# A change to a kernel

A Trainium2 kernel in raw Bass. Each change is traced through the code before it is run; then its result is given, and at the end why.

## The inputs

From the reference program:

~~~python
D_MODEL = 1024
BATCH = 1
SEQ = 256
DEPTH = 1
MEM_LEN = 256
EPS = 1e-6
S5_WIDTH = 512
S5_GROUP = 16
S5_GROUPS = S5_WIDTH // S5_GROUP
S5_STATE = 64
SGU_WIDTH = 1024
SGU_HEADS = 8
SGU_HEAD_DIM = SGU_WIDTH // SGU_HEADS
CHUNK = 128
XATTN_HEADS = 4
XATTN_HEAD_DIM = D_MODEL // XATTN_HEADS
D_FF = ((8 * D_MODEL // 3 + 255) // 256) * 256
OFF_U = S5_WIDTH
OFF_V = OFF_U + SGU_WIDTH
OFF_GA = OFF_V + SGU_WIDTH
OFF_GB = OFF_GA + D_MODEL
IN_COLS = OFF_GB + D_MODEL
DEPTH_2 = 2
GRID_W = 64
CTX_LEN = 256
HEAD_DIM = 64
BRANCH_WIDTH = D_MODEL // 2
FOURIER_GROUP_DIM = 64
FOURIER_GROUPS = BRANCH_WIDTH // FOURIER_GROUP_DIM
CONV_WIDTH = BRANCH_WIDTH
CONV_KERNEL = 31
GQA_Q_HEADS = BRANCH_WIDTH // HEAD_DIM
GQA_GROUP = 4
GQA_KV_HEADS = GQA_Q_HEADS // GQA_GROUP
DIFF_QK_DIM = HEAD_DIM
DIFF_V_DIM = 2 * HEAD_DIM
DIFF_HEADS = BRANCH_WIDTH // DIFF_V_DIM
N_BRANCH = 4
FFN_HIDDEN = -(-8 * D_MODEL // (3 * 256)) * 256
ROPE_BASE = 10000.0
Q_BLOCK = 128
LN_EPS = 1e-5
def setup_inputs(seed=0):
    out = dict(first_inputs(seed))
    for name, value in second_inputs(seed + 1).items():
        if name != "x":
            out[name + "_2"] = value
    return out
def setup_inputs(seed=0):
    import zlib
    import numpy as np
    out = dict(_drawn_inputs(seed))
    spreads = {}
    factors = {'mix_norm_g': 4.762,
     's5_lam_re': 8.0,
     's5_lam_im': 3.506,
     's5_log_step': 3.547,
     's5_b_re': 4.925,
     's5_b_im': 4.935,
     's5_c_re': 4.946,
     's5_c_im': 4.872,
     'sgu_ln_g': 8.0,
     'sgu_ln_b': 8.0,
     'sgu_bias': 7.574,
     'xattn_norm_g': 8.0,
     'mem_norm_g': 8.0,
     'ffn_norm_g': 3.892,
     'norm_mix_2': 8.0,
     'conv_b_2': 8.0,
     'conv_ln_g_2': 8.0,
     'conv_ln_b_2': 8.0,
     'q_norm_2': 8.0,
     'k_norm_2': 8.0,
     'lam_q1_2': 4.222,
     'lam_k1_2': 3.076,
     'lam_q2_2': 3.802,
     'lam_k2_2': 5.47,
     'diff_norm_2': 8.0,
     'norm_ffn_2': 6.851,
     'final_norm_2': 2.904}
    for name, (base, spread) in spreads.items():
        noise = np.random.default_rng([zlib.crc32(name.encode()), seed]).standard_normal(out[name].shape)
        drawn = base * np.exp(spread * noise) if base else spread * noise
        out[name] = __import__('jax').numpy.asarray(drawn.astype(out[name].dtype))
    for name, factor in factors.items():
        out[name] = (out[name] * factor).astype(out[name].dtype)
    return out
~~~

## The kernel

This version passes the check below. Parts that the changes do not touch are left out, as marked.

~~~python
from contextlib import ExitStack
import concourse.bass as bass
from concourse import mybir
import numpy as np
F32 = mybir.dt.float32
F32R = mybir.dt.float32r
ALU = mybir.AluOpType
ACT = mybir.ActivationFunctionType
AX = mybir.AxisListType
P = 128
T = 256
D = 1024
DC = D // P
HALF = 512
HC = HALF // P
F = 2816
FC = F // P
# ... lines 18 to 24 left out
HEAD = 64
# ... lines 26 to 36 left out
    at = 0
# ... lines 38 to 58 left out
BANKS = {"proj0": ((0, 1), (2, 3)), "gate1": ((0,), (1,), (2,), (0,)), "proj1": ((1, 2), (0, 1)),
# ... lines 60 to 66 left out
    at, uses = 0, [0] * 4
# ... lines 68 to 95 left out
DENSE_AT = {x: i for i, x in enumerate([x for x in EARLY if x[0] != "ada"])}
# ... lines 97 to 114 left out
def build(nc, t, out, consts):
    ctx = ExitStack()
    with ctx:
        def sb(name, shape, dt=F32):
            return ctx.enter_context(nc.sbuf_tensor(name, shape, dt))
        def sem(name):
            return ctx.enter_context(nc.semaphore(name))
# ... lines 122 to 137 left out
        behind_n = sb("behind_n", [P, 208])
        over = ExitStack()
        with over:
            hx = over.enter_context(nc.sbuf_tensor("hx", [P, DC, T], F32))
            hc = over.enter_context(nc.sbuf_tensor("hc", [P, DC, T], F32))
# ... lines 143 to 146 left out
        with over:
            kv = over.enter_context(nc.sbuf_tensor("kv", [P, 5632], F32))
# ... lines 149 to 151 left out
        rope = sb("rope", [P, 2, T])
# ... lines 153 to 157 left out
        swap = sb("swap", [P, P])
        dup = sb("dup", [P, 2, P])
# ... lines 160 to 171 left out
        soft = sb("soft", [P, 4, 4])
        q_scale = behind_n[:, 0:16].rearrange("p (a h) -> p a h", a=2)
# ... lines 174 to 179 stand in the diff
            hid_rest = over.enter_context(nc.sbuf_tensor("hid_rest", [P, FC, T], F32R))
        over = ExitStack()
        with over:
            b_high = over.enter_context(nc.sbuf_tensor("b_high", [P, HC, T], F32R))
            again = ExitStack()
            with again:
                b_sq = again.enter_context(nc.sbuf_tensor("b_sq", [P, HC, T], F32))
            b_rest = over.enter_context(nc.sbuf_tensor("b_rest", [P, HC, T], F32R))
            again = ExitStack()
            with again:
                work = again.enter_context(nc.sbuf_tensor("work", [P, 9216], F32))
# ... lines 191 to 199 left out
        acc = work[:, 2176:3200].rearrange("p (c t) -> p c t", c=HC)
        qk = work[:, 3200:4480].rearrange("p (c t) -> p c t", c=HC + 1)
        dq = work[:, 4480:5504].rearrange("p (c t) -> p c t", c=HC)
        t1 = work[:, 5504:6784].rearrange("p (c t) -> p c t", c=HC + 1)
        t2 = work[:, 6784:8064].rearrange("p (c t) -> p c t", c=HC + 1)
        oT = work[:, 8064:9088].rearrange("p (c t) -> p c t", c=HC)
# ... lines 206 to 221 left out
        kdup = kv[:, 0:1024].rearrange("p (h t) -> p h t", h=2)
        vrow = kv[:, 1024:1536].rearrange("p (a n) -> p a n", a=4)
        kdT = kv[:, 1536:3584].rearrange("p (h t) -> p h t", h=HC)
# ... lines 225 to 231 left out
        def kind_of(key):
            return key if key == "mem" else key[2:]
# ... lines 234 to 262 left out
        L = ctx.enter_context(nc.psum_tensor("L", [P, 4, 512], F32))
        M = ctx.enter_context(nc.psum_tensor("M", [P, 4, 512], F32))
# ... lines 265 to 268 left out
        high_ready, rest_ready, unit_done = sem("high_ready"), sem("rest_ready"), sem("unit_done")
# ... lines 270 to 276 left out
        x_out, s5_cblk, s5_add, ln_centred = sem("x_out"), sem("s5_cblk"), sem("s5_add"), sem("ln_centred")
        mid_in = [sem(f"mid_in{i}") for i in range(2)]
        fill_in = [sem(f"fill_in{i}") for i in range(2)]
        mid_done, fill_done, late_rows_in = sem("mid_done"), sem("fill_done"), sem("late_rows_in")
        bank_free = [sem(f"bank_free{i}") for i in range(4)]
        consts_in, params_in = sem("consts_in"), sem("params_in")
        sgu_in, dft_in, lam_in = sem("sgu_in"), sem("dft_in"), sem("lam_in")
        flats_set, dve_step, act_step, pool_step = sem("flats_set"), sem("dve_step"), sem("act_step"), sem("pool_step")
        turned, turned_out = sem("turned"), sem("turned_out")
        sq_ready, sum_ready, ms_ready, root_ready, scaled, n_high_ready, n_ready = [
            sem(x) for x in ("sq_ready", "sum_ready", "ms_ready", "root_ready", "scaled", "n_high_ready", "n_ready")]
        ada_row, ada_rows_in, mod_ready = sem("ada_row"), sem("ada_rows_in"), sem("mod_ready")
        silu_ready = sem("silu_ready")
        s5_act_in, s5_act, s5_coef_rows, s5_coef, s5_blk, s5_tab = [
            sem(x) for x in ("s5_act_in", "s5_act", "s5_coef_rows", "s5_coef", "s5_blk", "s5_tab")]
        s5_bt, s5_bu, s5_rot, s5_scan, s5_w, s5_y, s5_yout, xa_ready = [
            sem(x) for x in ("s5_bt", "s5_bu", "s5_rot", "s5_scan", "s5_w", "s5_y", "s5_yout", "xa_ready")]
        gelu_y, branch_ready, glu_sig, merged = [
            sem(x) for x in ("gelu_y", "branch_ready", "glu_sig", "merged")]
        ln_sum, ln_sq, ln_root, ln_ready, sgu_mm, sgu_out, m_split = [
            sem(x) for x in ("ln_sum", "ln_sq", "ln_root", "ln_ready", "sgu_mm", "sgu_out", "m_split")]
        h_ready, q_ready, k_ready, v_ready, scores, neg_max, expd, probs, probs_T, probs_T_high, attended, o_ready = [
            sem(x) for x in ("h_ready", "q_ready", "k_ready", "v_ready", "scores", "neg_max", "expd", "probs",
                             "probs_T", "probs_T_high", "attended", "o_ready")]
        probs_T_rest, op_high, op_rest = sem("probs_T_rest"), sem("op_high"), sem("op_rest")
        up_act, hid_ready = sem("up_act"), sem("hid_ready")
# ... lines 303 to 313 stand in the diff
        block = ctx.enter_context(nc.Block())
        def col(name, c, n=1):
# ... lines 316 to 329 left out
        def split_high(act, u):
# ... lines 331 to 335 left out
            nc.scalar.activation(w_high[:, u.first % 4, :], raw[:, u.first % 4, :], ACT.Copy).then_inc(high_ready, 1)
# ... lines 337 to 348 left out
        PASSES = (("c0", 0, 1), ("x0", 0, 0), ("c1", 1, 1), ("x1", 1, 0))
        NORM_H = [1, 2, 3, 4, 5, 6, 8, 7, 10, 9, 11, 12, 13]
        NORM_OF = {"c0": 4, "x0": 7, "c1": 9, "x1": 10}
        FFN_NORM = {"": 3, "c0": 6, "x0": 8, "x1": 11}
# ... lines 353 to 355 left out
        NORMS_BEHIND = {"mem": (3, 4, 5), "c0gqa": (6, 7), "x0gqa": (8, 9, 10), "x1gqa": (11,)}
        NEXT_NORM = {"": 4, "c0": 7, "x0": 9}
# ... lines 358 to 363 stand in the diff
        NREADY = {k: DC * i for i, k in enumerate((2, 3, 4, 6, 7, 8, 9, 10, 11))}
        NHIGH, NHIGH_EVENTS = {}, {}
        count = 0
        for x in ("yb", "merged", 2, "o_mem", 3, 4, "c0", 6, 7, "x0", 8, 9, 10, "x1", 11):
# ... lines 368 to 376 left out
        def evacuated(eng, name):
            for b in range(4):
                eng.wait_ge(bank_free[b], after(name, b))
# ... lines 380 to 391 left out
        def ended_at(key, i):
            return [(name, k) for name, k, q in quarters_at(key, i) if q == 3]
        TASKS = {}
        def _tasks():
            g = group = head = 0
            for key, heads, maps in [("mem", MEM_HEADS, 1)] + [(p + k, h, n) for p in ("c0", "x0", "x1")
                                                              for k, h, n in (("diff", DIFF_HEADS, 2), ("gqa", 8, 1))]:
                tasks = []
                for h in range(heads):
                    for qt in range(2):
                        for mp in range(maps):
                            tasks.append(dict(g=g, group=group, head=head, h=h, qt=qt, map=mp,
                                              whole=mp == maps - 1, end=mp == maps - 1 and qt == 1))
# ... lines 405 to 432 left out
        def split_of(key, what, h):
            kind, like = kind_of(key), operand(key, what, h)
            n, w, (home, at) = h // SHARE[kind][what], WORDS[kind][what], STORE[kind][what]
            other = hx_r if key[0] == "c" else hc_r
# ... lines 437 to 479 left out
        def _(sp):
# ... lines 481 to 575 left out
            for p, l in (("c0", 0), ("x0", 0), ("c1", 1), ("x1", 1)):
# ... lines 577 to 589 left out
                other = (hx if p == "c0" else hc)[:, :, :].rearrange("p a t -> p (a t)")
# ... lines 591 to 603 left out
        def _(pool):
            n = [0]
            def link(ins):
                n[0] += 1
                ins.then_inc(pool_step, 1)
                pool.wait_ge(pool_step, n[0])
# ... lines 610 to 633 left out
            def make_table(b):
# ... lines 635 to 652 left out
                pool.sem_inc(s5_tab, 1)
# ... lines 654 to 660 left out
                nc.gpsimd.tensor_tensor(m[:, 0, :], m[:, 0, :], m[:, 1, :], ALU.add).then_inc(sq_added, 1)
            pool.wait_ge(ada_row, 4)
            rows_to_columns(pool, 3, late_rows_in)
# ... lines 664 to 670 stand in the diff
                        high, rest = split_of(key, what, h)
                        pool.wait_ge(op_high, done)
                        nc.gpsimd.tensor_tensor(rest, src, high.bitcast(F32), ALU.subtract).then_inc(op_rest, 1)
# ... lines 674 to 679 left out
        def _(pe):
            mm = nc.tensor.matmul
# ... lines 682 to 736 left out
            def whole_units(name, k0, before={}):
                for k in range(k0, COUNT[name]):
                    if k in before:
                        before[k]()
                    for q in range(4):
                        quarter_unit(name, k, q)
            def cols_linear(name, before={}, chunk=None, start=0, xh=n_high, xr=n_rest):
                def one(u, j, k):
                    if isinstance(j, int) and j in before:
                        before[j]()
                    if chunk is not None and u.first == FIRST[name]:
                        first_unit(u, k, name, chunk, xh, xr)
                    else:
                        cols_unit(u, k, name, xh, xr)
                each_unit(pe, name, one, start)
# ... lines 752 to 897 left out
            def early_cols(x, acts, chunk=None):
                w, bank = early_begin(x)
# ... lines 900 to 910 left out
            def early_rows(x, acts):
                w, bank = early_begin(x)
# ... lines 913 to 975 left out
            def turn_blocks(q, i0):
                for k in range(4):
                    i, nblk = (4 * q + k) // 8, (4 * q + k) % 8
                    if i0 == "b":
                        src = bblk[:, i, 4 * nblk:4 * nblk + 4, :, :].rearrange("p n g c -> p (n g c)")
                    else:
                        src = cblk[:, i, nblk, :, :].rearrange("p g k -> p (g k)")
# ... lines 983 to 1078 left out
            def turn_modulation(l, bank):
# ... lines 1080 to 1082 left out
                nc.tensor.transpose(M[:, bank, 0:96], ada_rows[0:96, l, :], ident[0:96, 0:96]).then_inc(mod_turned, 1)
            cols_linear("mem_o", before={1: lambda: turn_modulation(0, 2), 2: lambda: pe.wait_ge(ada_row, ADA_GROUPS)}, chunk=split_chunk(2))
            pe.wait_ge(mod_ready, 1)
            rows_m = m[:, :, :].rearrange("p a t -> p (a t)").rearrange("p (a n) -> p a n", a=2)
            def feed_forward(pre):
# ... lines 1088 to 1094 left out
                before = {0: lambda: pe.wait_ge(hid_ready, all_hid - 1), FC // 2 - 1: lambda: pe.wait_ge(hid_ready, all_hid)}
# ... lines 1096 to 1099 left out
            for num, (p, l, s) in enumerate(PASSES):
                own = 0 if s == 0 else 2
                full = p != "c1"
                nf = FULL_OF.get(p)
                rx = ROPE_OF.get(p)
                first_chunk = normed_chunk(NORM_OF[p])
# ... lines 1106 to 1113 stand in the diff
                    ins.then_inc(four1, 1)
                def fourier_tokens():
                    pe.wait_ge(dft_in, 16 * (nf + 1))
                    pe.wait_ge(four1c, 4 * (nf + 1))
                    for c in range(HC):
                        for i, (a, k) in enumerate(((0, 0), (0, 1), (1, 0), (1, 1))):
                            ins = mm(M[:, c // 2, c % 2 * T:(c % 2 + 1) * T], y1[:, c, a, k * P:(k + 1) * P], dft256[:, k, a, :],
                                     start=i == 0, stop=i == 3)
                    ins.then_inc(four2, 1)
                def q_sums():
                    evacuated(pe, p + "q")
                    pe.wait_ge(four1c, 4 * (nf + 1))
                    for qt in range(2):
                        for c in range(HC):
                            ins = mm(M[:, 3, 8 * qt + 2 * c:8 * qt + 2 * c + 2], dq[:, c, qt * P:(qt + 1) * P], pair_ones[:, 0:P:HEAD],
                                     start=True, stop=True)
                    ins.then_inc(qn_sum, 1)
                def turn_v():
# ... lines 1132 to 1181 stand in the diff
                    fourier_heads()
# ... lines 1183 to 1190 stand in the diff
                else:
                    cols_linear(p + "kv", chunk=first_chunk)
                    cols_linear(p + "dk", before={1: lambda: (norm(10), turn_v())})
                    rows_linear(p + "dv", before={1: square_sums})
                    continue
                def conv_sums(k, src):
                    pe.wait_ge(conv_st, 2 * nf + k)
                    if k == 2:
                        head_read(1)
                    for c in range(HC):
                        ins = mm(M[:, 3, T:2 * T], ones[:, :], src[:, c, :], start=c == 0, stop=c == HC - 1)
                    ins.then_inc(conv_stc, 1)
                def head_read(k):
                    pe.wait_ge(o_ready, NHEADS[p + "diff"] - DIFF_HEADS + k)
                def head_sums(c):
                    pe.wait_ge(on_sq, 4 * nf + c + 2)
                    head_read(4 if c else 3)
# ... lines 1208 to 1233 stand in the diff
                whole_units(p + "gate2", 2)
                whole_units(p + "proj2", 0)
                cols_linear(p + "out", chunk=split_chunk(3 + nf))
# ... lines 1237 to 1246 left out
        def _(act):
            A = nc.scalar.activation
            def linear(name, one, beside={}, start=0):
                def step(u, j, k):
                    ahead_high(act, u, UNITS)
                    if one is not None:
                        act.wait_ge(unit_done, u.count(1))
                        ins = one(j, k, u)
                        if ins is not None:
                            ins.then_inc(bank_free[k % 4], 1)
                    if isinstance(j, int) and j in beside:
                        beside[j]()
                each_unit(act, name, step, start)
            def out_to(name, dst, func=ACT.Copy, scale=1.0, beside={}, start=0):
                linear(name, lambda j, k, u: A(dst[:, 2 * j:2 * j + 2, :].rearrange("p a t -> p (a t)"), L[:, k % 4, :], func,
                                               scale=scale), beside, start)
# ... lines 1263 to 1299 left out
            def gate_out(name, k):
# ... lines 1301 to 1303 left out
                bank = BANKS[name[2:]][k][0] if at else k
                A(gate[:, 2 * k:2 * k + 2, :].rearrange("p a t -> p (a t)"), L[:, bank, :], ACT.Tanh,
                  scale=0.5).then_inc(bank_free[bank], 1)
            def unit_ended(name, k, more=True):
                if name[2:6] == "gate":
                    gate_out(name, k)
                if more:
                    ahead_high(act, Unit(FIRST[name] + k + 1), UNITS)
            def attention(key, beside={}, ahead=None):
# ... lines 1313 to 1315 left out
                def split(at, only=None):
                    for what, h, x, _ in SPLITS[key, at]:
# ... lines 1318 to 1323 left out
                        src = operand(key, what, h)
                        A(split_of(key, what, h)[0], src, ACT.Copy).then_inc(op_high, 1)
# ... lines 1326 to 1335 left out
                def turned_high(x):
                    act.wait_ge(probs_T, x["group"] + 1)
                    if x["qt"] == 0 and x["head"]:
                        act.wait_ge(attended, x["head"])
                    A(th[:, 0:nk // P, x["qt"] * P:(x["qt"] + 1) * P],
                      turned_bank[x["group"] % 2][:, 0:nk].rearrange("p (c q) -> p c q", q=P), ACT.Copy).then_inc(probs_T_high, 1)
# ... lines 1342 to 1346 left out
                if kind_of(key) == "diff":
                    ahead_high(act, Unit(FIRST[fill_units(key)[0][0]]), UNITS)
                for i, x in enumerate(tasks):
# ... lines 1350 to 1364 stand in the diff
            act.dma_start(rows[:, 0, :], s5rows("s5_lam_re")).then_inc(rows_in, 16)
            act.dma_start(rows[:, 1, :], s5rows("s5_lam_im")).then_inc(rows_in, 16)
            def rows_of(ap):
                return ap.rearrange("l (r k) -> (l r) k", k=P) if len(ap.shape) == 2 else ap.rearrange("(r k) -> r k", k=P)
            at = 0
            for name in COLS:
                src = rows_of(t[name])
                act.dma_start(par[at:at + src.shape[0], 0:P], src).then_inc(params_in, 16)
# ... lines 1373 to 1408 left out
            def early(x):
# ... lines 1410 to 1417 left out
                bank = L[:, DENSE_AT[x] % 2, :]
# ... lines 1419 to 1422 left out
                if name == "mem_v":
                    dst, src = mem_v[:, :, k * T:(k + 1) * T], bank.rearrange("p (a n) -> p a n", a=2)
                else:
                    to = {"xa": xaT, "zu": zu, "mem_k": mem_kT}[name]
                    dst, src = to[:, 2 * k:2 * k + 2, :].rearrange("p a t -> p (a t)"), bank
# ... lines 1428 to 1464 left out
            A(sgu_wt.rearrange("p h t -> p (h t)"), M[:, 2:4, :].rearrange("p a n -> p (a n)"), ACT.Copy).then_inc(sgu_w_out, 1)
            act.wait_ge(s5_yout, 8)
            A(yT, yT, ACT.Gelu_apprx_tanh).then_inc(gelu_y, 1)
            act.wait_ge(gelu_y, 1)
            A(b_high[:, :, :], yT, ACT.Copy).then_inc(glu_sig, 1)
# ... lines 1470 to 1477 stand in the diff
                early(x)
            split_high(act, Unit(1))
# ... lines 1480 to 1482 left out
            A(n_high[:, :, :], n_x[:, :, :], ACT.Copy).then_inc(n_again_high, 1)
            def glu_out(j, k, u):
                for b in range(2):
                    A(ln_square[:, 512 * b:512 * (b + 1)], L[:, b, :], ACT.Sigmoid).then_inc(bank_free[b], 1)
            linear("glu", glu_out)
            act.wait_ge(glu_sig, 2)
            A(b_high[:, :, :], yT, ACT.Copy).then_inc(glu_sig, 1)
# ... lines 1490 to 1558 left out
            shift_of = {NORM_OF[p]: (lambda c, l=l, s=s: mod[:, l, s * 48 + c:s * 48 + c + 1]) for p, l, s in PASSES}
            feed_forward("", hx, lambda c: flat[:, 0:1])
            for num, (p, l, s) in enumerate(PASSES):
                h = hc if s else hx
# ... lines 1563 to 1572 stand in the diff
                def q_roots():
                    act.wait_ge(qn_sum, nf + 1)
                    A(q_scale[:, :, :].rearrange("p a h -> p (a h)"), M[:, 3, 0:16], ACT.Sqrt, scale=1.0 / HEAD, bias=flat[:, 2:3]).then_inc(qn_root, 1)
                if p == "c0":
                    act.wait_ge(late_rows_in, 16 * 8 * 3)
                    act.dma_start(rope[:, :, :], consts["rope"].rearrange("p (a t) -> p a t", a=2)).then_inc(consts_in, 16)
                if full:
                    act.dma_start(dft256, consts["dft256"].rearrange("p (s l k) -> p s l k", s=2, l=2)).then_inc(dft_in, 16)
                    conv_mid = conv_in[:, :, PAD:PAD + T]
                    act.wait_ge(conv_a, 2 * nf + 1)
# ... lines 1583 to 1589 stand in the diff
                    act.wait_ge(conv_a, 2 * nf + 2)
                    for c in range(HC):
                        A(y1[:, c, :, :].rearrange("p a k -> p (a k)"), M[:, c, :], ACT.Copy).then_inc(four1c, 1)
                def kv_out(j, k, u):
                    A(qk[:, HC, :], L[:, k, 0:T], ACT.Copy)
                    return A(oT[:, 0, :], L[:, k, T:2 * T], ACT.Copy)
                linear(p + "kv", kv_out, {0: q_roots if full else lambda: squares_of(10, hx)})
                def fourier_out():
                    act.wait_ge(four2, nf + 1)
                    for b in range(2):
                        A(b_high[:, 2 * b:2 * b + 2, :].rearrange("p a t -> p (a t)"), M[:, b, :], ACT.Copy).then_inc(z_ready, 1)
                def squares():
                    evacuated(act, p + "kv")
                    A(t2[:, HC, :], qk[:, HC, :], ACT.Square).then_inc(qk_sq, 1)
                def roots():
                    act.wait_ge(qk_ms, num + 1)
                    A(t2[:, HC, :], t2[:, HC, :], ACT.Sqrt).then_inc(qk_root, 1)
# ... lines 1607 to 1630 left out
                def conv_silu():
                    act.wait_ge(conv_n, 3 * nf + 3)
                    multiplied(act, p + "proj0")
                    for c in range(HC):
                        A(acc[:, c, :], acc[:, c, :], ACT.Silu, bias=col("conv_ln_b_2", 4 * l + c)).then_inc(conv_sig, 1)
                    act.wait_ge(conv_sig, 4 * (nf + 1))
                    A(b_high[:, :, :], acc, ACT.Copy).then_inc(z_ready, 1)
                def head_square(c):
                    act.wait_ge(o_ready, NHEADS[p + "diff"] - 3 + c)
                    act.wait_ge(branch_ready, 2 + 4 * nf + 2)
                    A(acc[:, c, :], oT[:, c, :], ACT.Square).then_inc(on_sq, 1)
                def head_roots():
                    act.wait_ge(on_ms, 2 * nf + 2)
                    A(dq, dq, ACT.Sqrt).then_inc(on_root, 1)
                def heads_high():
                    act.wait_ge(q_ready, nf + 1)
                    multiplied(act, p + "proj1")
                    A(b_high[:, :, :], oT, ACT.Copy).then_inc(z_ready, 1)
                act.wait_ge(merged, 8 + 16 * nf)
                out_to(p + "gate0", gate, ACT.Tanh, scale=0.5)
                linear(p + "proj0", None)
                act.wait_ge(v_ready, num + 1)
                if rx is not None:
                    act.wait_ge(d_rot, 4 * rx + 4)
# ... lines 1655 to 1663 stand in the diff
                A(b_high[:, :, :], og, ACT.Copy).then_inc(z_ready, 1)
                unit_ended(p + "gate2", 2)
                unit_ended(p + "gate2", 3)
                unit_ended(p + "proj2", 0)
                unit_ended(p + "proj2", 1, more=False)
# ... lines 1669 to 1679 left out
        def _(dve):
            V = nc.vector
            n = [0]
            def link(ins):
                n[0] += 1
                ins.then_inc(dve_step, 1)
                dve.wait_ge(dve_step, n[0])
            def linear(name, one=None, beside={}, start=0, until={}):
                def step(u, j, k):
                    ahead_rest(dve, u, UNITS)
                    if isinstance(j, int) and j in until:
                        until[j]()
                    if one is not None:
                        dve.wait_ge(unit_done, u.count(1))
                        one(j, k, u)
                    if isinstance(j, int) and j in beside:
                        beside[j]()
                each_unit(dve, name, step, start)
# ... lines 1698 to 1759 left out
            def unit_ended(name, k, more=True):
                if name[2:6] == "proj":
                    merge_unit(name, k)
                if more:
                    ahead_rest(dve, Unit(FIRST[name] + k + 1), UNITS)
# ... lines 1765 to 1787 left out
            def attention(key, out_of, negl=None, beside={}, ahead=None):
# ... lines 1789 to 1791 left out
                def negative_max(x):
                    dve.wait_ge(scores, x["g"] + 1)
                    top = V.tensor_reduce(soft[:, x["g"] % 4, 0:1], score_bank[x["g"] % 2][:, 0:nk], AX.X, ALU.max, negate=True)
                    if kind_of(key) == "gqa":
                        link(top)
                        V.tensor_tensor(soft[:, x["g"] % 4, 1:2], soft[:, x["g"] % 4, 0:1], q_scale[:, x["qt"], x["h"]:x["h"] + 1],
                                        ALU.mult).then_inc(neg_max, 1)
                    else:
                        top.then_inc(neg_max, 1)
# ... lines 1801 to 1813 left out
                def turned_rest(x):
                    dve.wait_ge(probs_T_high, x["group"] + 1)
                    at = slice(x["qt"] * P, (x["qt"] + 1) * P)
                    V.tensor_tensor(tr[:, 0:nk // P, at], turned_bank[x["group"] % 2][:, 0:nk].rearrange("p (c q) -> p c q", q=P),
                                    th[:, 0:nk // P, at].bitcast(F32), ALU.subtract).then_inc(probs_T_rest, 1)
# ... lines 1819 to 1821 left out
                if ahead is None:
                    negative_max(tasks[0])
                    negative_max(tasks[1])
                else:
                    ahead(lambda: (negative_max(tasks[0]), negative_max(tasks[1])))
                for i, x in enumerate(tasks):
# ... lines 1828 to 1850 stand in the diff
                ins.then_inc(dve_step, 1)
            dve.wait_ge(rows_in, 16 * 3)
# ... lines 1853 to 2067 left out
            def feed_forward(pre, h, gain, shift, out_gain):
# ... lines 2069 to 2112 left out
                else:
                    p_ = [x for x in PASSES if NORM_OF[x[0]] == next_][0]
                    g_, s_ = mix_gain(*p_[1:]), mix_shift(*p_[1:])
                    src = hc if p_[2] else hx
# ... lines 2117 to 2134 left out
            for num, (p, l, s) in enumerate(PASSES):
                h = hc if s else hx
                own, kk = (2, T) if s else (0, 0)
                full, nf, rx = p != "c1", FULL_OF.get(p), ROPE_OF.get(p)
# ... lines 2139 to 2146 left out
                def k_normed():
                    dve.wait_ge(qk_root, num + 1)
                    link(V.reciprocal(t2[:, HC, :], t2[:, HC, :]))
                    V.scalar_tensor_tensor(qk[:, HC, :], qk[:, HC, :], cols2[:, 4 + l:5 + l], t2[:, HC, :], ALU.mult, ALU.mult).then_inc(qk_n, 1)
                def q_scales():
                    dve.wait_ge(qn_root, nf + 1)
                    link(V.reciprocal(q_scale[:, :, :], q_scale[:, :, :]))
# ... lines 2154 to 2160 left out
                def taps(k0, n_):
                    with dve.Fori(k0, k0 + n_) as k:
                        for c in range(DVE_CHUNKS):
                            dve.wait_ge(conv_step, CONV_STEPS * nf + HC + DVE_CHUNKS * (k - 2) + c + 1)
                            V.scalar_tensor_tensor(acc[:, c, :], conv_in[:, c, bass.ds(k, T)], tapc[:, l, bass.ds(4 * k + c, 1)], acc[:, c, :],
                                                   ALU.mult, ALU.add).then_inc(conv_step, 1)
# ... lines 2167 to 2169 left out
                def fourier_split():
                    dve.wait_ge(z_ready, 5 * nf + 2)
# ... lines 2172 to 2194 stand in the diff
                    link(V.tensor_tensor(acc, acc, rstd[:, :].unsqueeze(1).to_broadcast((P, HC, T)), ALU.add))
                    dve.sem_inc(conv_n, 1)
# ... lines 2197 to 2221 left out
                V.tensor_tensor(mid, mid, t1[:, 0:HC, :], ALU.mult).then_inc(conv_a, 1)
                dve.wait_ge(conv_a, 2 * nf + 2)
                for c in range(HC):
                    V.tensor_scalar(acc[:, c, :], conv_in[:, c, 0:T], tapc[:, l, c:c + 1], col("conv_b_2", 4 * l + c),
                                    ALU.mult, ALU.add).then_inc(conv_step, 1)
# ... lines 2227 to 2241 stand in the diff
                    linear(p + "gate0", beside={0: lambda: taps(24, 2), 1: lambda: taps(26, 2), 2: lambda: taps(28, 2),
                                                3: lambda: taps(30, 1)})
                    linear(p + "proj0", four_merged)
                taps_done()
                def head_means(c):
                    dve.wait_ge(on_sum, 2 * nf + c // 2 + 1)
                    V.tensor_scalar(dq[:, c:c + 2, :].rearrange("p a t -> p (a t)"), M[:, 3, :], 1.0 / P, EPS,
                                    ALU.mult, ALU.add).then_inc(on_ms, 1)
# ... lines 2250 to 2259 left out
                attention(p + "diff", lambda h_, bank: V.tensor_copy(oT[:, h_, :], bank[:, 0:T]), lam[:, l, 5:6],
                          {1: conv_centre, 7: conv_mean_square, 9: conv_scale, 11: conv_split, 15: lambda: head_means(0)})
# ... lines 2262 to 2291 left out
def shape_constants():
# ... lines 2293 to 2306 left out
    rope = np.concatenate([np.cos(angles), np.sin(angles)], 1)
    a, b = np.arange(P) % HEAD, np.arange(P)
    swap = np.zeros((P, P))
    for c in range(P):
        swap[c + half if a[c] < half else c - half, c] = -1 if a[c] < half else 1
    dup = np.concatenate([(i == j % HEAD) * 1.0, (i == HEAD + j % HEAD) * 1.0], 1)
# ... lines 2313 to 2316 left out
def kernel(**inputs):
# ... lines 2318 to 2320 left out
    arrays, t, consts = {}, {}, {}
# ... lines 2322 to 2325 left out
    for name, a in shape_constants().items():
        arrays[f"const_{name}"] = a
        consts[name] = nc.dram_tensor(f"const_{name}", a.shape, mybir.dt.from_np(a.dtype), kind="ExternalInput").ap()
# ... lines 2329 to 2332 left out
~~~

## The check

Each version is built for the chip and then run in the instruction-level simulator with its race detector on. The run must end, and the outputs must be finite and agree with the reference within bounds. A version can fail by a data race, a semaphore race, a deadlock, NaN or inf, wrong values, a read of memory that it has not written, or a refusal by the build. The simulator fills memory that was never written with NaN and refuses most reads of bytes that still belong to an earlier tile.

## Change 1, to the kernel above

~~~diff
--- before.py
+++ after.py
@@ -174,6 +174,8 @@
         rstd = sb("rstd", [P, T])
         m = sb("m", [P, DC, T])
         gate = sb("gate", [P, DC, T])
+        rope_sign = behind_n[:, 16:17]
+        halves = [m[:, 0:HC, :], m[:, HC:DC, :]]
         over = ExitStack()
         with over:
             hid_high = over.enter_context(nc.sbuf_tensor("hid_high", [P, FC, T], F32R))
@@ -303,11 +305,12 @@
         z_ready, four1, four1c, four2 = sem("z_ready"), sem("four1"), sem("four1c"), sem("four2")
         conv_a, conv_sig, conv_step, conv_st, conv_stc, conv_root, conv_n = [
             sem(x) for x in ("conv_a", "conv_sig", "conv_step", "conv_st", "conv_stc", "conv_root", "conv_n")]
-        qk_sq, qk_sum, qk_ms, qk_root, qk_n, qk_rot, d_rot, kd_dup, kd_dupc = [
-            sem(x) for x in ("qk_sq", "qk_sum", "qk_ms", "qk_root", "qk_n", "qk_rot", "d_rot",
-                             "kd_dup", "kd_dupc")]
+        qk_sq, qk_sum, qk_ms, qk_root, qk_n, d_rot, kd_in = [
+            sem(x) for x in ("qk_sq", "qk_sum", "qk_ms", "qk_root", "qk_n", "d_rot",
+                             "kd_in")]
         qn_sum, qn_root = sem("qn_sum"), sem("qn_root")
         sq_added = sem("sq_added")
+        half_in = [sem(f"half_in_{x}") for x in ("q", "dq", "dk", "k")]
         on_sq, on_sum, on_ms, on_root = sem("on_sq"), sem("on_sum"), sem("on_ms"), sem("on_root")
         lam_dot, lam_exp = sem("lam_dot"), sem("lam_exp")
         stored, spilled, restored = sem("stored"), sem("spilled"), sem("restored")
@@ -358,6 +361,7 @@
         FULL_OF = {"c0": 0, "x0": 1, "x1": 2}
         ROPE_OF = {"x0": 0, "x1": 1}
         HID_OF = {"": 0, "c0": 1, "x0": 2, "x1": 3}
+        NUM_OF = {p[0]: i for i, p in enumerate(PASSES)}
         DVE_CHUNKS = HC
         CONV_STEPS = HC + DVE_CHUNKS * (TAPS - 1)
         SCALED = [DC * k for k in range(13)]
@@ -664,7 +668,35 @@
             add_squares(2)
             pool.wait_ge(ada_row, 5)
             rows_to_columns(pool, 4, late_rows_in)
+            def other_halves(i, dst, x):
+                for b in range(4):
+                    pool.dma_start(dst[32 * b:32 * (b + 1)], x[32 * (b ^ 1):32 * (b ^ 1) + 32]).then_inc(half_in[i], 16)
+            def rotation_operands(p, rx):
+                evacuated(pool, p + "q")
+                other_halves(0, halves[0], qk[:, 0:HC, :])
+                evacuated(pool, p + "dq")
+                other_halves(1, halves[1], dq)
+                evacuated(pool, p + "dk")
+                pool.wait_ge(d_rot, 4 * rx + 1)
+                other_halves(2, halves[0], t1[:, 0:HC, :])
+                pool.wait_ge(qk_n, NUM_OF[p] + 1)
+                pool.wait_ge(d_rot, 4 * rx + 2)
+                other_halves(3, halves[1][:, 0:1, :], qk[:, HC:HC + 1, :])
+            def doubled_keys(p):
+                pool.wait_ge(qk_n, NUM_OF[p] + 1)
+                if p in ROPE_OF:
+                    pool.wait_ge(d_rot, 4 * ROPE_OF[p] + 4)
+                at = T * PASSES[NUM_OF[p]][2]
+                for h in range(2):
+                    for a in range(2):
+                        pool.dma_start(kdup[HEAD * a:HEAD * (a + 1), h, at:at + T], qk[HEAD * h:HEAD * (h + 1), HC, :]).then_inc(kd_in, 16)
             for key in TASKS:
+                if key[2:] == "diff":
+                    if key == "x1diff":
+                        doubled_keys("c1")
+                    if key[:2] in ROPE_OF:
+                        rotation_operands(key[:2], ROPE_OF[key[:2]])
+                    doubled_keys(key[:2])
                 for at in range(-1, len(TASKS[key])):
                     for what, h, _, done in SPLITS[key, at]:
                         src = operand(key, what, h)
@@ -1106,8 +1138,6 @@
                 def fourier_heads():
                     evacuated(pe, p + "four")
                     pe.wait_ge(root_ready, NORM_OF[p] + (2 if p == "c0" else 1))
-                    if nf:
-                        pe.wait_ge(kd_dupc, num)
                     for c in range(HC):
                         for a in range(2):
                             ins = mm(M[:, c, a * T:(a + 1) * T], oT[:, c, a * P:(a + 1) * P], dft64[:, :], start=True, stop=True)
@@ -1132,50 +1162,17 @@
                     evacuated(pe, p + "kv")
                     if full:
                         pe.wait_ge(qn_root, nf + 1)
-                    if rx is not None:
-                        pe.wait_ge(d_rot, 4 * rx + 1)
                     for a in range(2):
                         ins = nc.tensor.transpose(M[:, 3, a * P:(a + 1) * P], oT[:, 0, a * P:(a + 1) * P], ident[:, :])
                     ins.then_inc(k_ready, 1)
                 def square_sums():
-                    if rx is not None:
-                        pe.wait_ge(d_rot, 4 * rx + 1)
                     pe.wait_ge(qk_sq, num + 1)
                     mm(M[:, 2, 0:T], pair_ones[:, :], t2[:, HC, :], start=True, stop=True).then_inc(qk_sum, 1)
-                def swap_halves(src, n, bank):
-                    for c in range(n):
-                        ins = mm(M[:, bank + c // 2, c % 2 * T:(c % 2 + 1) * T], swap[:, :], src[:, c, :], start=True, stop=True)
-                    ins.then_inc(qk_rot, 1)
-                def double_k(num, h, dst):
-                    if PASSES[num][0] in ROPE_OF:
-                        pe.wait_ge(d_rot, 4 * ROPE_OF[PASSES[num][0]] + 4)
-                    pe.wait_ge(qk_n, num + 1)
-                    pe.wait_ge(consts_in, 16 * 5)
-                    mm(dst, dup[:, h, :], qk[:, HC, :], start=True, stop=True).then_inc(kd_dup, 1)
-                def swap_q():
-                    pe.wait_ge(qn_root, nf + 1)
-                    swap_halves(qk, HC, 2)
-                def swap_dq():
-                    evacuated(pe, p + "dq")
-                    pe.wait_ge(branch_ready, 2 + 4 * nf + 1)
-                    swap_halves(dq, HC, 0)
-                def swap_dk():
-                    evacuated(pe, p + "dk")
-                    pe.wait_ge(qk_ms, num + 1)
-                    pe.wait_ge(v_ready, num + 1)
-                    swap_halves(t1, HC, 2)
-                def swap_k():
-                    pe.wait_ge(qk_n, num + 1)
-                    pe.wait_ge(d_rot, 4 * rx + 2)
-                    swap_halves(qk[:, HC:HC + 1, :], 1, 0)
                 if full:
                     cols_linear(p + "conv_u", chunk=first_chunk)
                     if p == "c0":
                         turn_modulation(1, 1)
                         norm(5)
-                    if p == "x1":
-                        double_k(num - 1, 0, M[:, 2, 0:T])
-                        double_k(num - 1, 1, M[:, 2, T:2 * T])
                     cols_linear(p + "conv_g")
                     cols_linear(p + "four")
                     cols_linear(p + "q")
@@ -1183,8 +1180,6 @@
                     cols_linear(p + "kv")
                     q_sums()
                     fourier_tokens()
-                    if rx is not None:
-                        swap_q()
                     cols_linear(p + "dq")
                     cols_linear(p + "dk", before={0: lambda: (turn_v(), square_sums())})
                     rows_linear(p + "dv")
@@ -1208,26 +1203,17 @@
                     for i in range(2):
                         ins = mm(M[:, 3, i * T:(i + 1) * T], ones[:, :], acc[:, c + i, :], start=True, stop=True)
                     ins.then_inc(on_sum, 1)
-                def both_k():
-                    head_read(2)
-                    for h in range(2):
-                        double_k(num, h, M[:, 3, h * T:(h + 1) * T])
-                if rx is not None:
-                    cols_linear(p + "gate0", before={0: swap_dq, 1: swap_dk, 2: swap_k})
-                    whole_units(p + "proj0", 0)
-                    pe.wait_ge(d_rot, 4 * rx + 4)
-                else:
-                    cols_linear(p + "gate0")
-                    whole_units(p + "proj0", 0)
+                cols_linear(p + "gate0")
+                whole_units(p + "proj0", 0)
                 pe.wait_ge(qk_n, num + 1)
                 pe.wait_ge(v_ready, num + 1)
                 def head_parts(a, qt):
                     return [((slice(a, a + HEAD), slice(qt * P, (qt + 1) * P)), (slice(a, a + HEAD), slice(None)))]
                 attention(p + "diff", p + "proj0", lambda h, mp, qt: head_parts(HEAD * mp, qt),
                           lambda h, bank: [(bank[:, 0:T], slice(0, P))],
-                          {0: lambda: conv_sums(1, acc), 6: lambda: conv_sums(2, b_sq), 10: both_k, 14: lambda: head_sums(0)},
+                          {0: lambda: conv_sums(1, acc), 6: lambda: conv_sums(2, b_sq), 14: lambda: head_sums(0)},
                           {0: lambda: pe.wait_ge(conv_n, 3 * nf + 1), 1: lambda: pe.wait_ge(conv_n, 3 * nf + 2),
-                           2: lambda: pe.wait_ge(kd_dupc, num + 1), 3: lambda: pe.wait_ge(on_ms, 2 * nf + 1)})
+                           3: lambda: pe.wait_ge(on_ms, 2 * nf + 1)})
                 attention(p + "gqa", p + "proj0", lambda h, mp, qt: head_parts(HEAD * (h % 2), qt),
                           lambda h, bank: [(bank[0:HEAD, 0:T], slice(0, HEAD))], {1: lambda: head_sums(2)},
                           {0: lambda: pe.wait_ge(on_ms, 2 * nf + 2)})
@@ -1350,15 +1336,24 @@
                     split(i)
                     if i + 1 < len(tasks):
                         exponentials(i + 1, tasks[i + 1])
-                    if i and tasks[i - 1]["whole"]:
-                        turned_high(tasks[i - 1])
-                    for name, k in ended_at(key, i - 1):
-                        unit_ended(name, k)
+                    if kind_of(key) == "diff":
+                        if x["whole"]:
+                            turned_high(x)
+                        for at in () if i % 2 else (i - 2, i - 1):
+                            for name, k in ended_at(key, at) if at >= -1 else ():
+                                unit_ended(name, k)
+                    else:
+                        if i and tasks[i - 1]["whole"]:
+                            turned_high(tasks[i - 1])
+                        for name, k in ended_at(key, i - 1):
+                            unit_ended(name, k)
                     if i in beside:
                         beside[i]()
-                turned_high(tasks[-1])
-                for name, k in ended_at(key, len(tasks) - 1):
-                    unit_ended(name, k)
+                if kind_of(key) != "diff":
+                    turned_high(tasks[-1])
+                for at in (len(tasks) - 2, len(tasks) - 1) if kind_of(key) == "diff" else (len(tasks) - 1,):
+                    for name, k in ended_at(key, at):
+                        unit_ended(name, k)
             def s5rows(name):
                 return t[name].rearrange("o d (n g) p -> (o d n) (g p)", g=2)
             act.dma_start(rows[:, 2, 0:2], t["s5_log_step"].rearrange("o d (n g) -> (o d n) g", g=2)).then_inc(rows_in, 16)
@@ -1470,8 +1465,6 @@
             split_high(act, Unit(0))
             act.wait_ge(ln_sum, 2)
             A(stats[:, :, 4], stats[:, :, 3], ACT.Sqrt).then_inc(ln_root, 1)
-            act.wait_ge(s5_tab, 7)
-            act.dma_start(dup[:, :, :], consts["dup"].rearrange("p (a k) -> p a k", a=2)).then_inc(consts_in, 16)
             act.wait_ge(early_done, EARLY_AT["ada", 31] + 1)
             ada_out(3, L[:, 2, :])
             for x in EARLY_END:
@@ -1563,10 +1556,6 @@
                 own = 2 if s else 0
                 full, nf, rx = p != "c1", FULL_OF.get(p), ROPE_OF.get(p)
                 kk = T if s else 0
-                def doubled_out(num, bank):
-                    at = T * PASSES[num][2]
-                    act.wait_ge(kd_dup, 2 * num + 2)
-                    A(kdup[:, :, at:at + T], M[:, bank, :].rearrange("p (h t) -> p h t", h=2), ACT.Copy).then_inc(kd_dupc, 1)
                 def q_out(j, k, u):
                     A(dq[:, 2 * j:2 * j + 2, :], L[:, k % 4, :].rearrange("p (a t) -> p a t", a=2), ACT.Square)
                     return A(qk[:, 2 * j:2 * j + 2, :], L[:, k % 4, :].rearrange("p (a t) -> p a t", a=2), ACT.Copy, scale=lam[:, l, 7:8])
@@ -1583,7 +1572,7 @@
                     beside = {0: lambda: squares_of(5, hx), 1: lambda: root_of(5)} if p == "c0" else {}
                     linear(p + "conv_u", lambda j, k, u: A(conv_mid[:, 2 * j:2 * j + 2, :],
                                                            L[:, k % 4, :].rearrange("p (a t) -> p a t", a=2), ACT.Copy), beside)
-                    out_to(p + "conv_g", t1, ACT.Sigmoid, beside={0: lambda: doubled_out(num - 1, 2)} if p == "x1" else {})
+                    out_to(p + "conv_g", t1, ACT.Sigmoid)
                     out_to(p + "four", oT)
                     linear(p + "q", q_out)
                     act.wait_ge(four1, nf + 1)
@@ -1655,9 +1644,8 @@
                 if p != "x1":
                     act.wait_ge(spilled, 16 * (nf + 1))
                 attention(p + "diff", {2: conv_squares, 8: conv_sqrt, 10: conv_silu,
-                                       11: lambda: doubled_out(num, 3),
                                        13: lambda: (head_square(0), head_square(1)), 15: lambda: head_square(2)})
-                act.wait_ge(kd_dupc, num + 1)
+                act.wait_ge(kd_in, 64 * (num + 1))
                 attention(p + "gqa", {0: lambda: head_square(3), 3: head_roots, 6: heads_high})
                 act.wait_ge(o_ready, NHEADS[p + "gqa"])
                 multiplied(act, p + "proj3")
@@ -1828,23 +1816,28 @@
                     normalise(i, x)
                     if (key, i - 2) in END_OF:
                         head_out(tasks[i - 2])
-                    if i and tasks[i - 1]["whole"]:
+                    if i and tasks[i - 1]["whole"] and kind_of(key) != "diff":
                         turned_rest(tasks[i - 1])
                     if kind_of(key) == "diff":
-                        for y in tasks[i + 1:i + 3] if i % 2 else ():
-                            negative_max(y)
+                        if x["whole"]:
+                            for y in tasks[i + 1:i + 3]:
+                                negative_max(y)
+                            turned_rest(x)
                     elif i + 2 < len(tasks):
                         negative_max(tasks[i + 2])
                     if i == 0 and kind_of(key) == "diff":
                         ahead_rest(dve, Unit(FIRST[fill_units(key)[0][0]]), UNITS)
-                    for name, k in ended_at(key, i - 1):
-                        unit_ended(name, k)
+                    for at in (i - 1,) if kind_of(key) != "diff" else () if i % 2 else (i - 2, i - 1):
+                        for name, k in ended_at(key, at) if at >= -1 else ():
+                            unit_ended(name, k)
                     if i in beside:
                         beside[i]()
-                turned_rest(tasks[-1])
+                if kind_of(key) != "diff":
+                    turned_rest(tasks[-1])
                 head_out(tasks[-1])
-                for name, k in ended_at(key, len(tasks) - 1):
-                    unit_ended(name, k)
+                for at in (len(tasks) - 2, len(tasks) - 1) if kind_of(key) == "diff" else (len(tasks) - 1,):
+                    for name, k in ended_at(key, at):
+                        unit_ended(name, k)
             R = lambda i: rows[:, i, :]
             def step(ins):
                 n[0] += 1
@@ -2172,23 +2165,24 @@
                     b_split(M[:, 0:2, :].rearrange("p b (c t) -> p (b c) t", c=2))
                 def bc(i, w):
                     return rope[:, i, :].unsqueeze(1).to_broadcast((P, w, T))
+                def signed_sines():
+                    dve.wait_ge(consts_in, 16 * 4)
+                    link(V.tensor_reduce(rope_sign, swap[:, :], AX.X, ALU.add, negate=True))
+                    link(V.tensor_scalar(rope[:, 1, :], rope[:, 1, :], rope_sign, None, ALU.mult))
+                def rotate(i, x, other, dst):
+                    dve.wait_ge(half_in[i], 64 * (rx + 1))
+                    w = x.shape[1]
+                    link(V.tensor_tensor(other, other, bc(1, w), ALU.mult))
+                    link(V.tensor_tensor(x, x, bc(0, w), ALU.mult))
+                    V.tensor_tensor(dst, x, other, ALU.add).then_inc(d_rot, 1)
                 def rotate_q():
-                    dve.wait_ge(consts_in, 16 * 5)
-                    dve.wait_ge(qk_rot, 4 * rx + 1)
-                    link(V.tensor_tensor(t2[:, 0:HC, :], M[:, 2:4, :].rearrange("p b (c t) -> p (b c) t", c=2), bc(1, HC), ALU.mult))
-                    link(V.tensor_tensor(qk[:, 0:HC, :], qk[:, 0:HC, :], bc(0, HC), ALU.mult))
-                    V.tensor_tensor(qk[:, 0:HC, :], qk[:, 0:HC, :], t2[:, 0:HC, :], ALU.add).then_inc(d_rot, 1)
+                    rotate(0, qk[:, 0:HC, :], halves[0], qk[:, 0:HC, :])
+                def rotate_dq():
+                    rotate(1, dq, halves[1], dq)
+                def rotate_dk():
+                    rotate(2, t1[:, 0:HC, :], halves[0], kdT[:, :, 0:T])
                 def rotate_k():
-                    dve.wait_ge(qk_rot, 4 * rx + 4)
-                    link(V.tensor_tensor(t2[:, HC, :], M[:, 0, 0:T], rope[:, 1, :], ALU.mult))
-                    link(V.tensor_tensor(qk[:, HC, :], qk[:, HC, :], rope[:, 0, :], ALU.mult))
-                    V.tensor_tensor(qk[:, HC, :], qk[:, HC, :], t2[:, HC, :], ALU.add).then_inc(d_rot, 1)
-                def rotate_d(i, src, dst):
-                    dve.wait_ge(qk_rot, 4 * rx + 2 + i)
-                    rot = M[:, 2 * i:2 * i + 2, :].rearrange("p b (c t) -> p (b c) t", c=2)
-                    link(V.tensor_tensor(oT, rot, bc(1, HC), ALU.mult))
-                    link(V.tensor_tensor(src, src, bc(0, HC), ALU.mult))
-                    V.tensor_tensor(dst, src, oT, ALU.add).then_inc(d_rot, 1)
+                    rotate(3, qk[:, HC:HC + 1, :], halves[1][:, 0:1, :], qk[:, HC:HC + 1, :])
                 def conv_centre():
                     dve.wait_ge(conv_stc, 2 * nf + 1)
                     link(V.tensor_scalar(rstd[:, :], M[:, 3, T:2 * T], -1.0 / HALF, None, ALU.mult))
@@ -2227,15 +2221,15 @@
                 linear(p + "four", beside={0: lambda: taps(1, 2), 1: lambda: taps(3, 2)})
                 linear(p + "q", beside={0: lambda: taps(5, 2), 1: lambda: taps(7, 2)})
                 linear(p + "kv", beside={0: lambda: taps(9, 3)})
-                linear(p + "dq", beside={0: lambda: (taps(12, 4), q_scales(), rotate_q() if rx is not None else None), 1: lambda: taps(16, 2)})
+                linear(p + "dq", beside={0: lambda: (taps(12, 4), q_scales(), rotate_q() if rx is not None else signed_sines()), 1: lambda: taps(16, 2)})
                 linear(p + "dk", beside={0: lambda: (v_out(), mean_squares(), fourier_split(), taps(18, 1)), 1: lambda: taps(19, 2)})
                 linear(p + "dv", beside={0: lambda: (k_normed(), taps(21, 1)), 1: lambda: taps(22, 2)})
                 evacuated(dve, p + "dv")
                 def four_merged(j, k, u):
                     merge_unit(p + "proj0", k)
                 if rx is not None:
-                    linear(p + "gate0", beside={0: lambda: rotate_d(0, dq, dq), 1: lambda: taps(24, 2),
-                                                2: lambda: rotate_d(1, t1[:, 0:HC, :], kdT[:, :, 0:T]),
+                    linear(p + "gate0", beside={0: rotate_dq, 1: lambda: taps(24, 2),
+                                                2: rotate_dk,
                                                 3: lambda: (rotate_k(), taps(26, 1))})
                     linear(p + "proj0", four_merged, {1: lambda: taps(29, 2)}, until={0: lambda: taps(27, 2)})
                 else:
~~~

### Trace

**Step 1. Hunks in order.**
- `rope_sign` is `behind_n[:, 16:17]`. `halves` are the two four-chunk halves of `m`.
- `qk_rot`, `kd_dup`, `kd_dupc` go. `kd_in` and four `half_in` come. `NUM_OF` is c0 0, x0 1, c1 2, x1 3.
- Pool: `other_halves`, `rotation_operands`, `doubled_keys` issue DMAs at the head of each diff key.
- PE: all swap and duplicate matmuls are removed, with their waits (`kd_dupc`, `consts_in` 80, several `d_rot`).
- ACT: `turned_high` and unit ends move in the diff attention. The `dup` load and `doubled_out` go. `kd_in` is awaited before gqa.
- DVE: `turned_rest` and unit ends move. `signed_sines` and `rotate` replace the PSUM rotations.

**Step 2. Is the sign right?** `swap[c + half, c] = -1` for a < 32 and `swap[c - half, c] = 1` otherwise. Row r with a < 32 holds the +1 at column r+32, so its negated sum is -1. Row r with a >= 32 holds -1, so its negated sum is +1. The old product gave out[c] = -x[c+32] for the low half and +x[c-32] for the high half. `32 * (b ^ 1)` pairs blocks 0/1 and 2/3, the same partners. `signed_sines` runs only in c0, the one full pass with `rx is None`, so the sines are signed once. The values agree.

**Step 3. Constants count.** The `dup` load is gone, so the total drops from 80 to 64, and `dve.wait_ge(consts_in, 16 * 4)` asks for all four. The full total leaves no ambiguity about which load landed. Other waits on `consts_in`, and any other users of column 16 of `behind_n`, are in left-out lines.

**Step 4. `half_in` counts.** Each call posts 4 x 16 = 64. x0 reaches 64 and `rx` 0 waits for 64; x1 reaches 128 and waits for 128. Every value is a full total, so partial completions cannot satisfy it. Two calls on one semaphore are a pass apart, with the first awaited by DVE before pass x1's q is produced.

**Step 5. Reuse of `halves`.** The dk copy into `halves[0]` follows `d_rot` 4rx+1, posted by the last add of `rotate_q`. The k copy into `halves[1][:, 0:1]` follows `d_rot` 4rx+2, posted by `rotate_dq`. DVE order is q in dq's beside, then dq, dk, k in gate0's, giving 1, 2, 3, 4. `four_merged` comes after gate0 on DVE. Sources qk, dq, t1 are copied after `evacuated`, and DVE multiplies them in place only after the matching `half_in`. The k source is copied after `qk_n`. These orderings are closed by their own waits. Partition moves go through DMA, which the Trainium skill permits through dim 0, used here.

**Step 6. `kd_in` counts.** c0 gives 64; x0 gives 128; on key x1diff `doubled_keys("c1")` gives 192 and x1 gives 256. ACT waits `64 * (num + 1)` with num 0, 1, 3: 64, 128, 256. Each is the full total. PE reads keys for gqa after the ACT and Pool splits, and the ACT split follows this wait.

**Step 7. Are the sources of the key copies held until the copies end?** The source is `qk[HEAD * h:HEAD * (h + 1), HC, :]`. Its next writer under the name `qk` is the following pass's `kv_out`: `A(qk[:, HC, :], L[:, k, 0:T], ACT.Copy)`.
- c0: ACT waits `kd_in` 64 before c0gqa, and x0's `kv_out` is later on ACT. Ordered.
- x0: `kd_in` 128 precedes c1's `kv_out`. Ordered.
- c1: that pass has no attention; PE `continue`s after dv. Its copies are issued when the Pool reaches x1diff, after `qk_n` reaches 3. Between them and x1's `kv_out` on ACT stand conv_u, conv_g, four and q. The question is which wait joins them.

**Step 8. Old code for c1.** `double_k(num - 1, ...)` ran on PE between conv_u and conv_g of x1. PE then waited `if nf: pe.wait_ge(kd_dupc, num)` in `fourier_heads`, and ACT ran `doubled_out(num - 1, 2)` beside conv_g, waiting `kd_dup`. ACT therefore passed the end of the reads before reaching kv. All of that is removed.

**Step 9. New code for c1.** ACT's `linear` step for kv waits `unit_done`, which comes from PE, and has no `kd_in` wait. `kd_in` is a new name, so only printed changed lines can wait on it, and the only such line is before x1gqa, after x1's kv. Completion of a DMA is known through its semaphore; later Pool compute instructions do not prove it. Could `half_in` do it indirectly? Its x1 increments come from other DMAs, and the Trainium skill's DMA page says two DMAs, even on one queue, are not ordered. Besides, DVE first waits for it in dq's beside, after kv. Does Pool even have to issue the c1 copies before x1 kv? Pool signals such as `op_rest` for x1diff come later in its stream. So nothing makes ACT's write of `qk[:, HC, :]` wait for the four copies that read it. The same region holds c1's keys for kdup columns 256 to 511, so a late copy would also take x1's keys. Usually the copies win in time by several linears, so values may look right, yet the accesses are unordered.

**Step 10. A second path to that write?** After the ACT write, DVE's `k_normed` also rewrites `qk[:, HC, :]` in x1 after `qk_root` 4; again no `kd_in`.

**Step 11. Diff attention reorder.** With i = 0, ACT handles ends of -1 (-2 is filtered out). At i = 1 it does `turned_high(x)` and no ends; at i = 2 it ends 0 and 1. At the tail, i = 15 turns and then 14 and 15 end. Every end from -1 to 15 occurs once on both ACT and DVE. `turned_rest` follows `turned_high` by `probs_T_high`. DVE issues the next two maxima before waiting, so PE scores are not starved of them. The PE body of attention is left out, so a cycle cannot be proved or excluded there.

**Step 12. Build.** No space is added; `tensor_tensor` operands are two SBUF fp32 tensors of equal shapes starting at partition 0. `rope_sign` is a legal [P, 1] scalar. No PSUM operand goes to Pool. Legal as printed.

**Step 13. Weighing.** The arithmetic, counts and buffer reuse hold. The deferred c1 key copy lost its protection against x1's `kv_out`, and no printed or possible `kd_in` wait restores it. The forecast is a data race on `qk[:, HC, :]` between the c1 copies and the ACT write in x1. A deadlock in the unseen attention order is a weaker possibility.

Verdict before the run: it fails with a data race (chance of passing: 17 in 100).

### Result

The version failed with a data race.

~~~text
RaceCondition: Single-core race (core 0)
WRITE(work) without proper synchronization with prior op READ(work) that updates kd_in to 160, but this WRITE only waited on kd_in >= 128. The prior op is SDMA packets on SWDGE queue 0 (qPoolDynamic) engines 0,1,2,3,4,5,6,7,8,9,10,11,12,13,14,15 (#53 on engine 0).
Prior Instruction I-1242 :  PL DMACopy out=[dt.float32@kv_set+360704:[[5632, 64], [1, 256]]] in=[dt.float32@work_set+4224:[[9216, 64], [1, 256]]] queue=qPoolDynamic mode=Copy oob_is_err=True cce_op=AluOpType.bypass single_packet=False ant_dge_precooked=False  update:S[kd_in]+=16
Current Instruction I-17788 : ACT Activation wait:S[unit_done]>=226 out=[dt.float32@work_set+4224:[[9216, 128], [1, 256]]] in=[dt.float32@L_set:[[2048, 128], [1, 256]], 0, 1, 0] func=ActivationFunctionType.Copy 
~~~

## Trying a fix

Steps 7 and 9 found this: I-1242 is c1's second key copy, `h` 0, `a` 1, reading `qk[:, HC, :]` at `work` column 4224 and raising `kd_in` to 160. x1's `kv_out`, I-17788, knows only 128. ACT must first wait for 192.

~~~diff
--- before.py
+++ after.py
@@ -1583,4 +1583,6 @@
                     A(qk[:, HC, :], L[:, k, 0:T], ACT.Copy)
                     return A(oT[:, 0, :], L[:, k, T:2 * T], ACT.Copy)
+                if p == "x1":
+                    act.wait_ge(kd_in, 64 * num)
                 linear(p + "kv", kv_out, {0: q_roots if full else lambda: squares_of(10, hx)})
                 def fourier_out():
~~~

With `num` 3 the wait asks for 192, the full total through c1, so all four reads end before `kv_out` writes; `k_normed` follows through its square and root. No cycle arises: the copies need `qk_n` 3 and earlier Pool work, and x1's own copies need its later `evacuated` waits. What remains is a hidden fault in x1's attention or its DMA writes to `m` and `kdup`; x0 having run the same lines makes that less likely. Chance of passing: 83 in 100.

The patched version passed the check.

The run confirms that the added wait closes the reported pair and that no second fault appears in the simulator; the patched version was not run on a chip. The patch cures the fault: 192 is the full total through c1, and every change-1 line stays. It gives up only the overlap of ACT's x1 kv stage, with the weight splits ahead in it, and c1 key copies still in flight.

## Why change 1 failed

The rule that decides the case comes from the Trainium skill's DMA page: only the full count of its completion semaphore shows that a DMA's data has landed. A finished read may also be known from something ordered after it, but nothing of that kind stood before x1's `kv_out` on ACT. Before the change the reader was a PE matmul, and `kd_dup` and `kd_dupc` carried its end to ACT and PE. A chip has no such order either, and a late copy would put x1's keys in c1's columns; how often it would be late was not run.

The trace in hindsight. The forecast was right. Steps 7 and 8 and the conclusion of step 9 decided it, and they hold: they name the buffer, the c1 copies, x1's `kv_out` as the writer, and the removed waits that had protected it.

One reason in step 9 is too broad. It says that two DMAs on one queue are not ordered, but within one ring a later packet's write comes after an earlier packet's read, and the hazard here is a read. What is not ordered there is a read or a write after an earlier write, and nothing is ordered across engines. The conclusion rests on step 9's next reason: DVE first waits for x1's `half_in` after kv, so no `half_in` wait stands before `kv_out`.

Step 6 on the order of the gqa splits and step 11 on PE not being starved rest partly on left-out lines. The patched version settles the doubts about values, the half copies, the sine sign and a deadlock from the new attention order, for the simulator only. Step 10's second writer, `k_normed`, follows `kv_out` in x1 through `qk_root`, so the repair's wait covers it too.

To carry over. When a matmul that reads a buffer is replaced by a DMA with its own semaphore, check that each later writer of the source is ordered after the read, for example by a wait on the full count, by a chain of waits that starts from one, or by a wait on something else that is ordered after the read. Look first at an iteration that skips the block holding that wait, as c1 skips attention here.
